# A change to a kernel

A Trainium2 kernel in raw Bass. Each change is traced through the code before it is run; then its result is given, and at the end why.

## The inputs

From the reference program:

~~~python
D_MODEL = 1024
BATCH = 1
SEQ = 1024
DEPTH = 2
HEAD_DIM = 64
RET_HEADS = 8
NSA_HEADS = 8
NSA_KV_GROUPS = 2
NSA_GROUP_SIZE = NSA_HEADS // NSA_KV_GROUPS
RET_W = RET_HEADS * HEAD_DIM
NSA_W = NSA_HEADS * HEAD_DIM
NSA_KV_W = NSA_KV_GROUPS * HEAD_DIM
N_BRANCHES = 3
EVEN_IN_W = 4 * RET_W + NSA_W + 2 * N_BRANCHES * NSA_KV_W + NSA_HEADS * N_BRANCHES
RET_CHUNK = 128
CMP_STRIDE = 16
CMP_BLOCK = 2 * CMP_STRIDE
CMP_HIDDEN = 128
SEL_BLOCK = 64
TOP_N = 8
WINDOW = 256
NSA_QBLOCK = 64
CONV_WIDTH = 3
N_GROUPS = 4
EXPERTS_PER_GROUP = 8
N_EXPERTS = N_GROUPS * EXPERTS_PER_GROUP
TOP_K_IN_GROUP = 2
D_EXPERT = 256
MOE_ROW_BLOCK = 256
N_EVEN = (DEPTH + 1) // 2
N_ODD = DEPTH // 2
RMS_EPS = 1e-6
NEG_INF = -1e30
F32 = jnp.float32
kernel_name = "hybrid_retention_nsa_shortconv_hmoe"
_drawn_inputs = setup_inputs
def setup_inputs(seed: int = 0) -> dict:
    key = jax.random.key(seed)
    k = jax.random.split(key, 24)
    nrm = lambda kk, shape, sc: jax.random.normal(kk, shape, F32) * sc
    d = HEAD_DIM
    return {
        "x": nrm(k[0], (BATCH, SEQ, D_MODEL), 1.0),
        "mix_norm_g": 1.0 + nrm(k[1], (DEPTH, D_MODEL), 0.02),
        "ffn_norm_g": 1.0 + nrm(k[2], (DEPTH, D_MODEL), 0.02),
        "ev_w_in": nrm(k[3], (N_EVEN, D_MODEL, EVEN_IN_W), D_MODEL ** -0.5),
        "ev_cmp_pe": nrm(k[4], (N_EVEN, 2, CMP_BLOCK, d), 0.1),
        "ev_w_cmp1": nrm(k[5], (N_EVEN, 2, CMP_BLOCK * d, CMP_HIDDEN), (CMP_BLOCK * d) ** -0.5),
        "ev_w_cmp2": nrm(k[6], (N_EVEN, 2, CMP_HIDDEN, d), CMP_HIDDEN ** -0.5),
        "ev_q_norm_g": 1.0 + nrm(k[7], (N_EVEN, d), 0.02),
        "ev_k_norm_g": 1.0 + nrm(k[8], (N_EVEN, N_BRANCHES, d), 0.02),
        "ev_ret_norm_g": 1.0 + nrm(k[9], (N_EVEN, d), 0.02),
        "ev_w_out": nrm(k[10], (N_EVEN, RET_W + NSA_W, D_MODEL), (RET_W + NSA_W) ** -0.5),
        "od_w_in": nrm(k[11], (N_ODD, D_MODEL, 3 * D_MODEL), D_MODEL ** -0.5),
        "od_conv_w": nrm(k[12], (N_ODD, CONV_WIDTH, D_MODEL), CONV_WIDTH ** -0.5),
        "od_conv_b": nrm(k[13], (N_ODD, D_MODEL), 0.01),
        "od_w_out": nrm(k[14], (N_ODD, D_MODEL, D_MODEL), D_MODEL ** -0.5),
        "moe_wg_group": nrm(k[15], (DEPTH, D_MODEL, N_GROUPS), D_MODEL ** -0.5),
        "moe_bg_group": nrm(k[16], (DEPTH, N_GROUPS), 0.01),
        "moe_wg_expert": nrm(k[17], (DEPTH, D_MODEL, N_EXPERTS), D_MODEL ** -0.5),
        "moe_bg_expert": nrm(k[18], (DEPTH, N_EXPERTS), 0.01),
        "moe_w_gate": nrm(k[19], (DEPTH, N_EXPERTS, D_MODEL, D_EXPERT), D_MODEL ** -0.5),
        "moe_w_up": nrm(k[20], (DEPTH, N_EXPERTS, D_MODEL, D_EXPERT), D_MODEL ** -0.5),
        "moe_w_down": nrm(k[21], (DEPTH, N_EXPERTS, D_EXPERT, D_MODEL), D_EXPERT ** -0.5),
    }
def setup_inputs(seed=0):
    import zlib
    import numpy as np
    out = dict(_drawn_inputs(seed))
    spreads = {}
    factors = {'ev_q_norm_g': 3.473, 'ev_k_norm_g': 3.525, 'od_conv_b': 3.837, 'moe_bg_group': 3.819}
    for name, (base, spread) in spreads.items():
        noise = np.random.default_rng([zlib.crc32(name.encode()), seed]).standard_normal(out[name].shape)
        drawn = base * np.exp(spread * noise) if base else spread * noise
        out[name] = __import__('jax').numpy.asarray(drawn.astype(out[name].dtype))
    for name, factor in factors.items():
        out[name] = (out[name] * factor).astype(out[name].dtype)
    return out
~~~

## The kernel

This version passes the check below. Parts that the changes do not touch are left out, as marked.

~~~python
import numpy as np
import concourse.bass as bass
from concourse import mybir
from contextlib import ExitStack
F32 = mybir.dt.float32
F32R = mybir.dt.float32r
BF16 = mybir.dt.bfloat16
I32 = mybir.dt.int32
ALU = mybir.AluOpType
ACT = mybir.ActivationFunctionType
X = mybir.AxisListType.X
ds = bass.ds
P = 128
S = 1024
D = 1024
NT = S // P
# ... lines 17 to 20 left out
G = 2
R = NH // G
# ... lines 23 to 36 left out
NG = 4
EPG = 8
NE = NG * EPG
DE = 256
EPS = 1e-6
NEG = -1e30
COLS = 512
class Pool_:
# ... lines 45 to 59 left out
    def sb(self, name, shape, dt=F32, side=None):
        return self.ctx.enter_context(self.nc.sbuf_tensor(f"{self.name}_{name}", shape, dt, side=side))
    def sb_twice(self, name, shape, dt=F32R, side="right"):
        with self.nc.sbuf_tensor(f"{self.name}_{name}", shape, dt, side=side) as first:
            pass
        return first, self.sb(name + "_again", shape, F32, side=side)
    def ps(self, name, shape, dt=F32):
        return self.ctx.enter_context(self.nc.psum_tensor(f"{self.name}_{name}", shape, dt))
    def sem(self, name):
        self.used.append(self.nc.alloc_semaphore(f"{self.name}_{name}"))
        return self.used[-1]
    def sems(self, name, n=2):
        return [self.sem(f"{name}{j}") for j in range(n)]
def row_of(vec, n=P):
    return bass.AP(tensor=vec.tensor, offset=vec.offset, ap=[[0, n]] + [list(x) for x in vec.ap])
def warm_up(pe, bank, a, b, n=18):
    for _ in range(n):
        pe.matmul(bank, a, b, start=True, stop=True)
# ... lines 78 to 102 left out
class Split:
# ... lines 104 to 116 left out
    def tokens(self):
        first, n = 2 * KT * 2 * DE + 2 * DE // P * D, 2 * KT * P
        return [self.all[:, first + j * n:first + (j + 1) * n].rearrange("p (u k n) -> p u k n", u=2, k=KT) for j in range(2)]
class FirstWeights:
# ... lines 121 to 123 left out
        self.loaded = m.sems("first_loaded", 4)
    def load(self, sp, b):
        for c in range(2):
            at = slice(c * (KT // 2), (c + 1) * (KT // 2))
            sp.dma_start(self.raw[b][:, at, :], self.w_k[:, at, b * COLS:(b + 1) * COLS]).then_inc(self.loaded[2 * b + c], 16)
def project_and_retain(nc, name, src, gain, w, width, out, ret_gain, con, y_out, cst, region, ahead):
# ... lines 130 to 132 left out
    XS, BANKS = 3, 3
    PAIRS = RH // 2
    VALUES, GATE, QUERIES = 2, 3, 4
    with Pool_(nc, name) as m:
# ... lines 137 to 144 left out
        eps = m.sb("eps", [P, 1])
# ... lines 146 to 161 left out
        ps = m.ps("ps", [P, BANKS, COLS])
        ps_t = [t[:].rearrange("p a b n -> p (a b) n") for t in (ps_a, ps_s)]
        ps_y = ps_a[:].rearrange("p a b n -> p a (b n)")
        gain_loaded, eps_ready = m.sem("gain_loaded"), m.sem("eps_ready")
# ... lines 166 to 184 left out
        with nc.Block(no_gpsimd_drain=True) as block:
# ... lines 186 to 314 left out
            def _(dve):
                def low(b, c):
                    at, n = slice(c * HALF, (c + 1) * HALF), wide[b]
                    dve.wait_ge(hi_ready[c], b + 1)
                    dve.tensor_tensor(w_lo[:, b % 2, at, 0:n], raw[:, c, :, 0:n],
                                      w_hi[:, b % 2, at, 0:n].bitcast(F32), ALU.subtract).then_inc(lo_ready[c], 1)
# ... lines 321 to 478 left out
NOWHERE = 4 * S
EXPERT_BUFFERS = 4
class ExpertData:
    def __init__(self, m, w_gate, w_up, w_down, region):
# ... lines 483 to 485 left out
        self.piece_hi, self.piece_lo = m.sems("piece_hi", 3), m.sems("piece_lo", 3)
# ... lines 487 to 498 left out
    def take_rest(self, m):
        lent = len(self.gu)
        gu = m.sb("w_gu", [P, EXPERT_BUFFERS - lent, 2, KT, DE])
        down = m.sb("w_d", [P, EXPERT_BUFFERS - lent, DE // P, D])
        self.later_rows = m.sb("xg", [P, EXPERT_BUFFERS - 2, D])[:] if self.lent_rows is None else self.lent_rows
# ... lines 504 to 506 left out
        self.lent = lent
# ... lines 508 to 513 left out
                     self.w_down[ds(e, 1), :, :].rearrange("a (p k) n -> p (a k) n", k=DE // P)
                     ).then_inc(self.down_loaded[buffer], 16)
# ... lines 516 to 528 stand in the diff
            in_offset=bass.IndirectOffsetOnAxis(ap=self.idx[:, e, 0:1], axis=0),
            bounds_check=last_token, oob_is_err=False).then_inc(self.gathered[e % EXPERT_BUFFERS], 16)
def project_and_route(nc, name, xT_hi, xT_lo, ahead, residual, stream_out, gain, w_group, b_group, w_expert, b_expert,
                      xn_dram, table, gates, most, cst, data, lists, rows=None):
    NL = NG + NE
    HALF = KT // 2
    CB = D // COLS
    RS = 3
    with Pool_(nc, name) as m:
        raw = ahead.raw
        if rows is not None:
            attended, retained, x_hi, x_lo, mixer = rows
            retained_loaded = m.sems("retained_loaded", NT)
            x_turned, x_high, x_low = m.sem("x_turned"), m.sem("x_high"), m.sem("x_low")
# ... lines 543 to 545 left out
        hT = m.sb("hT", [P, 2, KT, P])
# ... lines 547 to 550 left out
        eps = m.sb("eps", [P, 1])
        ssq, root, rstd = (m.sb(n, [P, NT]) for n in ("ssq", "root", "rstd"))
# ... lines 553 to 572 stand in the diff
        multiplied, h_ready, summed, rooted, normed = (
            m.sem(n) for n in ("multiplied", "h_ready", "summed", "rooted", "normed"))
# ... lines 575 to 583 stand in the diff
                if rows is not None:
                    for t in range(NT):
                        sp.dma_start(retained[:, t, :], mixer[t * P:(t + 1) * P, :]).then_inc(retained_loaded[t], 16)
                else:
                    ahead.load(sp, 1)
# ... lines 589 to 597 left out
                sp.dma_start(wr[:, :, 0:NG], w_group.rearrange("(k p) n -> p k n", p=P)).then_inc(consts_loaded, 16)
                sp.dma_start(wr[:, :, NG:NL], w_expert.rearrange("(k p) n -> p k n", p=P)).then_inc(consts_loaded, 16)
                sp.dma_start(gains_T[:], gain.rearrange("(k p) -> p k", p=P), allow_slow_non_contiguous=True
                             ).then_inc(consts_loaded, 16)
                sp.dma_start(bias[:, 0:NG], row_of(b_group)).then_inc(consts_loaded, 16)
                sp.dma_start(bias[:, NG:NL], row_of(b_expert)).then_inc(consts_loaded, 16)
                sp.wait_ge(filled, 1)
                sp.dma_start(table.rearrange("(p r) c -> p (r c)", p=P), nowhere[:]).then_inc(cleared, 16)
                for t in range(NT):
# ... lines 607 to 616 left out
                    if rows is not None and t == NT - 2:
                        sp.wait_ge(x_turned, NT)
# ... lines 619 to 630 left out
            def _(pool):
                pool.memset(nowhere[:], NOWHERE).then_inc(filled, 1)
                pool.iota(codes[:, :, :, 0], pattern=[[0, 2], [P, NT]], base=0, channel_multiplier=1)
# ... lines 634 to 656 stand in the diff
                    b, c = divmod(p, 2)
                    at = slice(c * HALF, (c + 1) * HALF)
                    act.wait_ge(raw_loaded[p], 16)
                    act.activation(w_hi[:, b, at, :], raw[b][:, at, :], ACT.Copy).then_inc(w_high, 1)
                def squares(t):
# ... lines 662 to 664 left out
                    act.activation(xn[:, t % 2, :], h[:, t % RS, :], ACT.Square, accum_out=ssq[:, t:t + 1]).then_inc(summed, 1)
                    act.wait_ge(summed, t + 1)
                    act.activation(root[:, t:t + 1], ssq[:, t:t + 1], ACT.Sqrt, bias=eps[:], scale=1.0 / D).then_inc(rooted, 1)
                def take_turned(t):
# ... lines 669 to 671 left out
                    act.activation(hT[:, t % 2, :, :], ps_t[:], ACT.Copy).then_inc(hT_ready, 1)
                def take_rows(t):
                    act.wait_ge(x_turned, t + 1)
# ... lines 675 to 687 left out
                act.wait_ge(eps_ready, 1)
# ... lines 689 to 694 left out
                for piece in range(3):
                    act.wait_ge(*((data.down_loaded[0], 16) if piece == 2 else (data.gu_loaded[0], 32)))
                    act.activation(data.parts[piece][0], data.raw(piece, 0), ACT.Copy).then_inc(data.piece_hi[piece], 1)
# ... lines 698 to 703 stand in the diff
                    b, c = divmod(p, 2)
                    at = slice(c * HALF, (c + 1) * HALF)
                    dve.wait_ge(w_high, p + 1)
                    dve.tensor_tensor(w_lo[:, b, at, :], raw[b][:, at, :], w_hi[:, b, at, :].bitcast(F32), ALU.subtract
                                      ).then_inc(w_low, 1)
                def add_residual(t, b):
                    at = slice(b * COLS, (b + 1) * COLS)
# ... lines 711 to 713 left out
                    dve.tensor_tensor(h[:, t % RS, at], ps_o[:, t % 2, at], h[:, t % RS, at], ALU.add).then_inc(h_ready, 1)
                def norm(t):
                    dve.wait_ge(rooted, t + 1)
                    dve.reciprocal(rstd[:, t:t + 1], root[:, t:t + 1])
                    dve.drain()
                    dve.scalar_tensor_tensor(xn[:, t % 2, :].rearrange("q (k p) -> q p k", k=KT),
# ... lines 720 to 733 stand in the diff
                    dve.scalar_tensor_tensor(lg_t, ps_l[:, t % 2, 0:NL], rstd[:, t:t + 1], bias[:], ALU.mult, ALU.add
                                             ).then_inc(logits_out, 1)
# ... lines 736 to 772 stand in the diff
                                      ).then_inc(x_low, 1)
                dve.memset(eps[:], EPS).then_inc(eps_ready, 1)
                low(0)
                if rows is not None:
                    rest_of_rows(0)
# ... lines 778 to 783 stand in the diff
                    if t:
                        norm(t - 1)
# ... lines 786 to 789 left out
                    if t:
                        choose_group(t - 1)
# ... lines 792 to 804 stand in the diff
                dve.tensor_copy(most[:], most_f[:])
                dve.wait_ge(exps, 2)
                dve.tensor_reduce(gsum, e4[:], X, ALU.add)
                dve.drain()
                dve.scalar_tensor_tensor(least, e2, 1.0, gsum, ALU.add, ALU.mult)
                dve.drain()
                dve.reciprocal(gates[:, 0:NT], least)
# ... lines 812 to 818 stand in the diff
            @block.tensor
            def _(pe):
                def multiply(t, b, half):
                    if half == 0 and t >= 2:
                        pe.wait_ge(h_ready, 2 * (t - 2) + b + 1)
                    cols = slice(b * COLS, (b + 1) * COLS)
# ... lines 825 to 837 left out
                def turn_rows(t):
# ... lines 839 to 844 left out
                    last.then_inc(x_turned, 1)
# ... lines 846 to 853 left out
                def router(t):
# ... lines 855 to 857 left out
                    for k in range(KT):
                        last = pe.matmul(ps_l[:, t % 2, 0:NL], hT[:, t % 2, k, :], wr[:, k, :], start=(k == 0), stop=(k == KT - 1))
                    last.then_inc(logits, 1)
# ... lines 861 to 870 stand in the diff
                else:
                    warm_up(pe, ps_o[:, 1, 0:COLS], xT_hi[:, 0, 0:P], xT_hi[:, 0, 0:COLS], 12)
                for t in range(NT):
# ... lines 874 to 881 left out
                    if t == 1:
                        pe.wait_ge(wr_ready, 1)
                        pe.wait_ge(bf_ready, 1)
# ... lines 885 to 899 stand in the diff
    def load(self, sp, tiles):
        for t in tiles:
            sp.dma_start(self.rows[:, t, :], self.src[t * P:(t + 1) * P, :]).then_inc(self.loaded[t], 16)
    def load_again(self, sp, loaded):
        for t in range(NT):
            sp.dma_start(self.rows[:, t, :], self.src[t * P:(t + 1) * P, :]).then_inc(loaded, 16)
def experts(nc, name, data, lists, slots, most, ident, following):
    U, B = 8, EXPERT_BUFFERS
    STEPS = NE // U
    with Pool_(nc, name) as m:
# ... lines 910 to 914 left out
        ps_x = m.ps("ps_x", [P, KT, P])
        ps_h = m.ps("ps_h", [P, 2, 2 * DE])
        ps_t = m.ps("ps_t", [P, 2, 2 * P])
        ps_y = m.ps("ps_y", [P, D])
        xg, gu_loaded, down_loaded = data.xg, data.gu_loaded, data.down_loaded
        HALF = KT // 2
# ... lines 921 to 927 stand in the diff
        x_hi_ready, x_lo_ready, silu_ready = m.sem("x_hi_ready"), m.sem("x_lo_ready"), m.sem("silu_ready")
        hid_ready = m.sems("hid_ready")
# ... lines 930 to 958 left out
        with nc.Block(no_gpsimd_drain=True) as block:
            @block.sync
            def _(sp):
                def load_weights(expert, u, split):
                    sp.wait_ge(piece_lo[SECOND], split)
                    data.load_gate_up(sp, expert, u % B)
                    sp.wait_ge(piece_lo[DOWN], split)
                    data.load_down(sp, expert, u % B)
                def round_(w, i):
                    n = w * STEPS + i
                    for u in range(U):
                        split = sp.snap(n * U + (u - B + 1))
# ... lines 971 to 976 stand in the diff
                    load_weights(u, u, u - B + 1)
# ... lines 978 to 982 left out
                for piece in (SECOND, DOWN):
                    sp.wait_ge(piece_lo[piece], NE - B + 1)
                following.load(sp, range(NT - 2))
                for e in range(2):
                    sp.wait_ge(x_turned[e], NE // B)
                following.load(sp, range(NT - 2, NT))
                def landed():
                    for t in range(NT):
                        sp.wait_ge(following.loaded[t], 16)
# ... lines 992 to 997 left out
            def _(pool):
                last_token, last_slot = pool.to_reg(S - 1), pool.to_reg(2 * S - 1)
                full = fullest(pool)
                def gather(w, e):
                    pool.wait_ge(x_turned[e % B], w * (NE // B) + e // B)
                    pool.sem_inc(apart, 1)
                    lists.gather(pool, e, xg[e % B], last_token)
                def scatter(w, e):
                    pool.wait_ge(y_out, w * NE + (e + 1))
                    pool.sem_inc(apart, 1)
                    pool.indirect_dma_start(
                        out=slots, out_offset=bass.IndirectOffsetOnAxis(ap=idx[:, e, 1:2], axis=0),
# ... lines 1010 to 1018 stand in the diff
                        gather(w, e)
                def rest(w):
                    for e in range(NE):
                        if e + B < NE:
                            gather(w, e + B)
# ... lines 1024 to 1032 left out
                def landed():
                    for t in range(NT - 2, NT):
                        pool.wait_ge(following.loaded[t], 16)
                later_waves(pool, full, wave, landed)
            @block.tensor
            def _(pe):
                def turn_x(n, u):
                    pe.wait_ge(gathered[u % B], 16 * uses(n, u) + 16)
                    pe.wait_ge(x_lo_ready, n * U + u)
                    for k in range(KT):
                        last = pe.transpose(ps_x[:, k, :], xg[u % B][:, k * P:(k + 1) * P], ident[:])
                    last.then_inc(x_turned[u % B], 1)
# ... lines 1045 to 1060 left out
                def down(n, u, hi=d_hi, lo=d_lo):
                    pe.wait_ge(h_lo_ready, n * U + (u + 1))
                    pe.wait_ge(piece_lo[DOWN], n * U + (u + 1))
                    pe.wait_ge(y_out, n * U + u)
                    for half in range(D // COLS):
                        at = slice(half * COLS, (half + 1) * COLS)
# ... lines 1067 to 1069 left out
                                                 start=(k == 0 and j == 0), stop=(k == DE // P - 1 and j == 2))
                    last.then_inc(piece_used[DOWN], 1)
# ... lines 1072 to 1079 stand in the diff
                    gate_up(*this, SECOND)
                    if following:
                        turn_x(*following)
# ... lines 1083 to 1088 left out
            def _(act):
                def high(n, u, piece):
                    if piece == FIRST:
                        act.wait_ge(gu_loaded[u % B], 32 * uses(n, u) + 32)
                    if piece == DOWN:
                        act.wait_ge(down_loaded[u % B], 16 * uses(n, u) + 16)
                    act.wait_ge(piece_used[piece], n * U + u)
                    act.activation(data.parts[piece][0], data.raw(piece, u % B), ACT.Copy).then_inc(piece_hi[piece], 1)
                def high_last(n, u):
                    act.wait_ge(down_loaded[u % B], 16 * uses(n, u) + 16)
                    act.wait_ge(piece_used[FIRST], n * U + (u + 1))
                    act.activation(last_down[0], data.raw(DOWN, u % B), ACT.Copy).then_inc(piece_hi[DOWN], 1)
                def tokens(n, u):
                    act.wait_ge(x_turned[u % B], uses(n, u) + 1)
                    act.activation(x_hi[:, u % 2, :, :], ps_x[:], ACT.Copy).then_inc(x_hi_ready, 1)
                def gate(n, u):
                    act.wait_ge(piece_used[SECOND], n * U + (u + 1))
                    act.wait_ge(hid_ready[u % 2], n * (U // 2) + u // 2)
                    act.activation(silu[:, u % 2, :], ps_h[:, u % 2, 0:DE], ACT.Silu).then_inc(silu_ready, 1)
                def hidden(n, u):
                    act.wait_ge(h_turned, n * U + (u + 1))
                    act.wait_ge(piece_used[DOWN], n * U + (u - 1) if u else n * U)
                    act.activation(h_hi[:, u % 2, :, :], ps_t[:, u % 2, :], ACT.Copy).then_inc(h_hi_ready, 1)
                def rows_out(n, u):
                    act.wait_ge(piece_used[DOWN], n * U + (u + 1))
                    act.wait_ge(scattered[(u - 2) % U], 16 * (n + (u >= 2)))
                    act.activation(y[:, u % 2, :], ps_y[:], ACT.Copy).then_inc(y_out, 1)
                def start(n):
                    if not isinstance(n, int):
                        act.wait_ge(piece_used[DOWN], n * U)
                        for piece in range(3):
# ... lines 1120 to 1127 stand in the diff
                    if following:
                        high(*following, FIRST)
# ... lines 1130 to 1132 left out
                    if following:
                        tokens(*following)
# ... lines 1135 to 1143 left out
            def _(dve):
                def low(n, u, piece):
                    dve.wait_ge(piece_hi[piece], n * U + (u + 1))
                    hi, lo = data.parts[piece]
                    dve.tensor_tensor(lo, data.raw(piece, u % B), hi.bitcast(F32), ALU.subtract).then_inc(piece_lo[piece], 1)
                def low_last(n, u):
                    dve.wait_ge(piece_hi[DOWN], n * U + (u + 1))
                    hi, lo = last_down
                    dve.tensor_tensor(lo, data.raw(DOWN, u % B), hi.bitcast(F32), ALU.subtract).then_inc(piece_lo[DOWN], 1)
                def tokens(n, u):
                    dve.wait_ge(x_hi_ready, n * U + (u + 1))
                    dve.tensor_tensor(x_lo[:, u % 2, :, :], ps_x[:], x_hi[:, u % 2, :, :].bitcast(F32), ALU.subtract
                                      ).then_inc(x_lo_ready, 1)
                def product(n, u):
                    dve.wait_ge(silu_ready, n * U + (u + 1))
                    dve.tensor_tensor(hid[:, u % 2, :].rearrange("q (k p) -> q p k", p=P),
                                      silu[:, u % 2, :].rearrange("q (p k) -> q p k", p=P),
                                      ps_h[:, u % 2, DE:2 * DE].rearrange("q (p k) -> q p k", p=P), ALU.mult
                                      ).then_inc(hid_ready[u % 2], 1)
                def hidden(n, u):
                    dve.wait_ge(h_hi_ready, n * U + (u + 1))
                    dve.tensor_tensor(h_lo[:, u % 2, :, :], ps_t[:, u % 2, :].rearrange("p (k n) -> p k n", k=DE // P),
# ... lines 1166 to 1177 stand in the diff
                    if following:
                        low(*following, FIRST)
                    else:
                        low_last(*this)
                    product(*this)
                    if following:
# ... lines 1184 to 1190 stand in the diff
def constants(nc, cst, block):
    @block.gpsimd
    def _(pool):
        pool.memset(cst.ident[:], 0.0)
        pool.memset(cst.ones[:], 1.0)
        pool.iota(cst.iota_i[:, 0, :], pattern=[[1, 64]], base=0, channel_multiplier=0)
        pool.iota(cst.iota_i[:, 1, :], pattern=[[1, 64]], base=-64, channel_multiplier=0)
        pool.drain()
        pool.affine_select(out=cst.ident[:], in_=cst.ident[:], compare_op=ALU.not_equal, fill=1.0, base=0,
                           pattern=[[-1, P]], channel_multiplier=1)
        pool.affine_select(out=cst.before[:], in_=cst.ones[:], compare_op=ALU.is_gt, fill=0.0, base=0,
                           pattern=[[1, P]], channel_multiplier=-1)
# ... lines 1203 to 1205 left out
def mix_and_conv(nc, name, ahead_rows, slots, gates, gain, mix_out, cst, w, conv_w, conv_b, zT_hi, zT_lo, z_places, ahead, region):
    PARTS = (1, 2, 0)
    YA = 4
    with Pool_(nc, name) as m:
# ... lines 1210 to 1221 left out
        eps = m.sb("eps", [P, 1])
# ... lines 1223 to 1227 left out
        ps = m.ps("ps", [P, 3, S])
        ps_t = m.ps("ps_t", [P, KT, P])
        ya_loaded = m.sems("ya_loaded", YA)
        gain_loaded, eps_ready, stored = m.sem("gain_loaded"), m.sem("eps_ready"), m.sem("stored")
# ... lines 1232 to 1238 left out
        with nc.Block() as block:
# ... lines 1240 to 1314 left out
            def _(dve):
# ... lines 1316 to 1334 left out
                def low(i, j):
                    dve.wait_ge(hi_ready[j], i + 1)
                    here = raw_0 if isinstance(i, int) and i == 0 else raw
                    dve.tensor_tensor(w_lo[:, j, :, :], here[:, j, :, :], w_hi[:, j, :, :].bitcast(F32),
                                      ALU.subtract).then_inc(lo_ready[j], 1)
# ... lines 1340 to 1379 left out
            def _(pe):
# ... lines 1381 to 1397 left out
                first, second = range(KT // 2), range(KT // 2, KT)
# ... lines 1399 to 1416 left out
def shape_constants():
# ... lines 1418 to 1420 left out
    pos = np.arange(P, dtype=f)
# ... lines 1422 to 1436 left out
        self.proj, self.loaded = proj, m.sems("head_rows_loaded", NT)
# ... lines 1438 to 1440 left out
def prepare_attention(nc, name, proj, q_gain, k_gains, pe, w1, w2, cst, con, keep, ahead):
# ... lines 1442 to 1446 left out
    BATCH = NT // BATCHES
    N = BATCH * NH
    with Pool_(nc, name) as m:
# ... lines 1450 to 1457 left out
        eps = m.sb("eps", [P, 1])
# ... lines 1459 to 1471 left out
        best = m.sb("best", [P, BATCH * G, 8])
        pT = m.sb("pT", [P, 2, NH // 2, P])
        bank = m.ps("bank", [P, 8, COLS])
# ... lines 1475 to 1482 left out
        ps_o = [bank[:, u, :] for u in (2, 7)]
# ... lines 1484 to 1489 left out
        eps_ready, gains_ready, masks_ready, n_squared, n_summed, n_rooted, rows_added, n_ready = (
            m.sem(n) for n in ("eps_ready", "gains_ready", "masks_ready", "n_squared", "n_summed", "n_rooted", "rows_added",
                               "n_ready"))
        n_turned, q_taken, q_taken_2, k_taken = (m.sem(n) for n in ("n_turned", "q_taken", "q_taken_2", "k_taken"))
        x_turned, xb_ready, h_done, hid_ready = (m.sem(n) for n in ("x_turned", "xb_ready", "h_done", "hid_ready"))
# ... lines 1495 to 1501 left out
        with nc.Block(no_gpsimd_drain=True) as block:
# ... lines 1503 to 1627 left out
            def _(dve):
# ... lines 1629 to 1669 left out
                def maximum(b):
# ... lines 1671 to 1858 left out
def sparse_attend(nc, name, cst, keep, ahead):
# ... lines 1860 to 1892 left out
    with Pool_(nc, name) as m:
# ... lines 1894 to 1898 left out
        low = m.sb("low", [P, 2, 2, R])
# ... lines 1900 to 1904 left out
        ps_o = m.ps("ps_o", [P, 2, COLS])
# ... lines 1906 to 1912 left out
        with nc.Block() as block:
            @block.tensor
            def _(pe):
# ... lines 1916 to 1920 left out
                def job(n, b, hs):
# ... lines 1922 to 1933 left out
                    for i, h in enumerate(hs):
                        for a in range(first, t + 1, COLS // P):
# ... lines 1936 to 1945 left out
                            last = pe.matmul(ps_m[:, q % 2, bank, 0:k * P], QP[0:TOP, u, g * R + h, :],
                                             KP[0:TOP, b, g, a * P:(a + k) * P], start=not masks, stop=True,
                                             skip_group_check=True)
# ... lines 1949 to 1955 left out
                def score(n, i):
# ... lines 1957 to 1972 left out
                    for mask in masks:
                        pe.matmul(out, keep.ident_b[:], mask.unsqueeze(1).to_broadcast([P, R, P]), start=True, stop=False,
                                  skip_group_check=True)
                    at = slice(j * P, (j + 1) * P)
                    pe.matmul(out, KP[0:ALL, b, g, at], QP[0:ALL, u, heads(g), :], start=not masks, stop=False,
                              skip_group_check=True)
                    pe.matmul(out, KB[:, b, g, at], QB[:, u, heads(g), :], start=False, stop=True,
                              skip_group_check=True).then_inc(scored, 1)
                def weigh(n, i):
# ... lines 1982 to 1988 left out
                    for h in range(R):
                        last = pe.matmul(ps_o[:, b, h * P:(h + 1) * P], prob[:, c % 4, h * P:(h + 1) * P],
                                         keep.v_all[:, v_at:v_at + P], start=(j == first_tile(t, b) and h == 0), stop=(j == t),
                                         skip_group_check=True)
# ... lines 1993 to 2268 left out
        self.ident, self.ones, self.before = (m.sb(n, [P, P]) for n in ("ident", "ones", "before"))
        self.iota, self.iota_i = m.sb("iota", [P, 64]), m.sb("iota_i", [P, 2, 64], I32)
        self.from_64 = m.sb("from_64", [P, 64])
# ... lines 2272 to 2288 left out
~~~

## The check

Each version is built for the chip and then run in the instruction-level simulator with its race detector on. The run must end, and the outputs must be finite and agree with the reference within bounds. A version can fail by a data race, a semaphore race, a deadlock, NaN or inf, wrong values, a read of memory that it has not written, or a refusal by the build. The simulator fills memory that was never written with NaN and refuses most reads of bytes that still belong to an earlier tile.

## Change 1, to the kernel above

~~~diff
--- before.py
+++ after.py
@@ -516,13 +516,13 @@
 class Lists:
     def __init__(self, m, table, xn_dram):
         self.idx = m.sb("idx", [P, NE, 2], I32)
-        self.loaded = m.sem("idx_loaded")
+        self.loaded, self.ready, self.listed = m.sem("idx_loaded"), m.sem("idx_ready"), m.sem("idx_listed")
         self.gathered = m.sems("gathered", EXPERT_BUFFERS)
         self.table = table.rearrange("(s e) c -> s e c", e=NE)
         self.xn_dram = xn_dram
     def load(self, pool, w):
         pool.dma_start(self.idx[:], self.table[ds(w * P, P), :, :]).then_inc(self.loaded, 16)
-        pool.wait_ge(self.loaded, w * 16 + 16)
+        pool.wait_ge(self.loaded, w * 16)
     def gather(self, pool, e, rows, last_token):
         pool.indirect_dma_start(
             out=rows, out_offset=None, in_=self.xn_dram,
@@ -553,20 +553,26 @@
         nowhere = m.sb("nowhere", [P, NE * CAP * 2 // P], I32)
         codes = m.sb("codes", [P, 2, NT, 2], I32)
         dest = m.sb("dest", [P, 2, NT], I32)
-        dest_f = m.sb("dest_f", [P, 2, NT])
+        rank, code = m.sb("rank", [P, 2, NT]), m.sb("code", [P, 2, NT])
+        places, places_i = m.sb("places", [P, P]), m.sb("places_i", [P, P], I32)
+        placed_at = m.sb("placed_at", [P, 2, 2, P])
+        two_of, e_at, e_f = m.sb("two_of", [P, NT, 8]), m.sb("e_at", [P, NT, 8], mybir.dt.uint32), m.sb("e_f", [P, NT, 2])
+        later_half, listing = m.sb("later_half", [P, NE]), m.sb("listing", [P, NE])
         before_b, ones_b = m.sb("before_b", [P, P], BF16), m.sb("ones_b", [P, P], BF16)
         lg = m.sb("lg", [P, NT, NL])
         v4, t4, e4 = (m.sb(n, [P, NT, NG]) for n in ("v4", "t4", "e4"))
-        em, v32, pos = (m.sb(n, [P, NT, NE]) for n in ("em", "v32", "pos"))
-        chosen = m.sb("chosen", [P, 2, NT, NE])
+        em = m.sb("em", [P, NT, NE])
+        v32 = m.sb("v32", [P, 2, 2, NE])
+        chosen = m.sb("chosen", [P, 2, 2, NE])
         both = m.sb("both", [P, NT, NE], BF16)
         small = m.sb("small", [P, 8, NT])
-        top, gsum, best, second, e2, den, least = (small[:, j, :] for j in range(7))
+        top, gsum, e2, den, least = (small[:, j, :] for j in range(5))
         most_f = m.sb("most_f", [P, 1])
         ps_o = m.ps("ps_o", [P, 2, D])
         ps_t = m.ps("ps_t", [P, KT, P])
         ps_l = m.ps("ps_l", [P, 2, COLS // 2])
         ps_c = m.ps("ps_c", [P, 2, COLS // 2])
+        ps_i = ps_c[:, 1, P:P + NE]
         raw_loaded = ahead.loaded
         w_high, w_low, consts_loaded = m.sem("w_high"), m.sem("w_low"), m.sem("consts_loaded")
         res_loaded, h_stored, xn_stored = m.sems("res_loaded", RS), m.sems("h_stored", RS), m.sems("xn_stored", 2)
@@ -575,9 +581,10 @@
         turned, hT_ready, logits, logits_out = (m.sem(n) for n in ("turned", "hT_ready", "logits", "logits_out"))
         wr_ready = m.sem("wr_ready")
         picked, counted, counts_out, dest_ready = (m.sem(n) for n in ("picked", "counted", "counts_out", "dest_ready"))
-        eps_ready, bf_ready, filled, cleared, coded, listed = (
-            m.sem(n) for n in ("eps_ready", "bf_ready", "filled", "cleared", "coded", "listed"))
+        eps_ready, bf_ready, filled, cleared, places_ready = (
+            m.sem(n) for n in ("eps_ready", "bf_ready", "filled", "cleared", "places_ready"))
         shifted, exps = m.sem("shifted"), m.sem("exps")
+        placed, some_listed, list_taken = m.sem("placed"), m.sem("some_listed"), m.sem("list_taken")
         with nc.Block(no_gpsimd_drain=True) as block:
             @block.sync
             def _(sp):
@@ -634,23 +641,29 @@
                 pool.iota(codes[:, :, :, 1], pattern=[[S, 2], [P, NT]], base=0, channel_multiplier=1)
                 pool.tensor_copy(before_b[:], cst.before[:])
                 pool.tensor_copy(ones_b[:], cst.ones[:]).then_inc(bf_ready, 1)
+                pool.iota(places_i[:], pattern=[[1, P]], base=0, channel_multiplier=0)
+                pool.drain()
+                pool.tensor_copy(places[:], places_i[:])
+                pool.tensor_scalar(code[:], codes[:, :, :, 1], -float(NOWHERE), None, ALU.add).then_inc(places_ready, 1)
                 last_token = pool.to_reg(S - 1)
                 pool.wait_ge(w_low, 2 * CB)
                 pool.memset(data.first_rows, 0.0)
                 pool.drain()
                 pool.wait_ge(cleared, 16)
-                for t in range(NT):
+                def to_table(t):
                     pool.wait_ge(dest_ready, t + 1)
                     for c in range(2):
                         pool.indirect_dma_start(
                             out=table, out_offset=bass.IndirectOffsetOnAxis(ap=dest[:, c, t:t + 1], axis=0),
-                            in_=codes[:, c, t, :], in_offset=None).then_inc(listed, 16)
-                pool.wait_ge(listed, 16 * 2 * NT)
-                lists.load(pool, 0)
+                            in_=codes[:, c, t, :], in_offset=None).then_inc(lists.listed, 16)
+                for t in range(NT - 1):
+                    to_table(t)
                 for s in range(2):
                     pool.wait_ge(xn_stored[s], 16 * (NT // 2))
+                pool.wait_ge(lists.ready, 1)
                 for e in range(2):
                     lists.gather(pool, e, data.xg[e], last_token)
+                to_table(NT - 1)
             @block.scalar
             def _(act):
                 def high(p):
@@ -698,6 +711,7 @@
                 act.wait_ge(shifted, 1)
                 act.activation(e4[:], t4[:], ACT.Exp).then_inc(exps, 1)
                 act.activation(e2, den, ACT.Exp).then_inc(exps, 1)
+                act.activation(small[:, 5, 0:1], eps[:], ACT.Silu)
             @block.vector
             def _(dve):
                 def low(p):
@@ -720,14 +734,6 @@
                                              h[:, t % RS, :].rearrange("q (p k) -> q p k", k=KT), rstd[:, t:t + 1],
                                              gains[:].rearrange("q (p k) -> q p k", k=KT),
                                              ALU.mult, ALU.mult).then_inc(normed, 1)
-                def lowest(t, values, maximum, n, v):
-                    dve.scalar_tensor_tensor(v, values, maximum[:, t:t + 1], cst.from_64[:, 0:n], ALU.is_equal, ALU.mult)
-                    dve.drain()
-                    dve.tensor_reduce(least[:, t:t + 1], v, X, ALU.min)
-                    dve.drain()
-                def one_hot(t, out, values, maximum, n, v):
-                    lowest(t, values, maximum, n, v)
-                    return dve.tensor_scalar(out, v, least[:, t:t + 1], None, ALU.is_equal)
                 def choose_group(t):
                     lg_t, v4_t, em_t = lg[:, t, :], v4[:, t, :], em[:, t, :]
                     dve.wait_ge(logits, t + 1)
@@ -736,37 +742,60 @@
                     dve.drain()
                     dve.tensor_reduce(top[:, t:t + 1], lg_t[:, 0:NG], X, ALU.max)
                     dve.drain()
-                    lowest(t, lg_t[:, 0:NG], top, NG, v4_t)
+                    dve.scalar_tensor_tensor(v4_t, lg_t[:, 0:NG], top[:, t:t + 1], cst.from_64[:, 0:NG], ALU.is_equal, ALU.mult)
+                    dve.drain()
+                    dve.tensor_reduce(least[:, t:t + 1], v4_t, X, ALU.min)
+                    dve.drain()
                     dve.tensor_scalar(v4_t, v4_t, least[:, t:t + 1], NEG, ALU.not_equal, ALU.mult)
                     dve.drain()
                     dve.tensor_tensor(em_t.rearrange("p (g e) -> p g e", g=NG),
                                       lg_t[:, NG:NL].rearrange("p (g e) -> p g e", g=NG),
                                       v4_t.unsqueeze(2).to_broadcast([P, NG, EPG]), ALU.add)
                 def choose_experts(t):
-                    em_t, v_t = em[:, t, :], v32[:, t, :]
-                    dve.drain()
-                    dve.tensor_reduce(best[:, t:t + 1], em_t, X, ALU.max)
-                    dve.drain()
-                    one_hot(t, chosen[:, 0, t, :], em_t, best, NE, v_t)
-                    dve.drain()
-                    dve.scalar_tensor_tensor(em_t, chosen[:, 0, t, :], 2 * NEG, em_t, ALU.mult, ALU.add)
-                    dve.drain()
-                    dve.tensor_reduce(second[:, t:t + 1], em_t, X, ALU.max)
-                    dve.drain()
-                    one_hot(t, chosen[:, 1, t, :], em_t, second, NE, v_t)
-                    dve.drain()
-                    dve.tensor_tensor(both[:, t, :], chosen[:, 0, t, :], chosen[:, 1, t, :], ALU.add).then_inc(picked, 1)
+                    em_t = em[:, t, :]
+                    dve.drain()
+                    if t >= 2:
+                        dve.wait_ge(some_listed, t - 1)
+                    dve.max(two_of[:, t, :], em_t)
+                    dve.drain()
+                    dve.max_index(e_at[:, t, :], two_of[:, t, :], em_t)
+                    dve.drain()
+                    dve.tensor_copy(e_f[:, t, :], e_at[:, t, 0:2])
+                    dve.drain()
+                    dve.tensor_scalar(chosen[:, 0, t % 2, :], cst.iota[:, 0:NE], e_f[:, t, 0:1], None, ALU.is_equal)
+                    dve.drain()
+                    dve.scalar_tensor_tensor(both[:, t, :], cst.iota[:, 0:NE], e_f[:, t, 1:2], chosen[:, 0, t % 2, :],
+                                             ALU.is_equal, ALU.add).then_inc(picked, 1)
+                    dve.tensor_scalar(chosen[:, 1, t % 2, :], cst.iota[:, 0:NE], e_f[:, t, 1:2], None, ALU.is_equal)
+                    dve.drain()
                 def place(t):
                     dve.wait_ge(counted, t + 1)
-                    dve.scalar_tensor_tensor(pos[:, t, :], ps_c[:, 0, 0:NE], float(NE), cst.iota[:, 0:NE], ALU.mult, ALU.add
-                                             ).then_inc(counts_out, 1)
-                    dve.drain()
                     for c in range(2):
-                        dve.tensor_tensor(v32[:, t, :], chosen[:, c, t, :], pos[:, t, :], ALU.mult)
-                        dve.drain()
-                        dve.tensor_reduce(dest_f[:, c, t:t + 1], v32[:, t, :], X, ALU.add)
-                        dve.drain()
-                    dve.tensor_copy(dest[:, :, t], dest_f[:, :, t]).then_inc(dest_ready, 1)
+                        last = dve.scalar_tensor_tensor(v32[:, c, t % 2, :], ps_c[:, 0, 0:NE], 1.0, chosen[:, c, t % 2, :], ALU.mult, ALU.mult,
+                                                        accum_out=rank[:, c, t:t + 1])
+                    last.then_inc(counts_out, 1)
+                    dve.drain()
+                    if t >= 2:
+                        dve.wait_ge(some_listed, t - 1)
+                    for c in range(2):
+                        dve.tensor_scalar(placed_at[:, c, t % 2, :], places[:], rank[:, c, t:t + 1], code[:, c, t:t + 1],
+                                          ALU.is_equal, ALU.mult).then_inc(placed, 1)
+                    dve.scalar_tensor_tensor(dest[:, :, t], rank[:, :, t], float(NE), e_f[:, t, :], ALU.mult, ALU.add
+                                             ).then_inc(dest_ready, 1)
+                def take_list(t):
+                    dve.wait_ge(some_listed, t + 1)
+                    if t == 0:
+                        dve.tensor_copy(listing[:], ps_i).then_inc(list_taken, 1)
+                    else:
+                        dve.tensor_tensor(listing[:], ps_i, listing[:], ALU.add).then_inc(list_taken, 1)
+                    dve.drain()
+                def first_lists():
+                    take_list(NT - 1)
+                    dve.tensor_scalar(later_half[:], listing[:], float(S - NOWHERE), -float(S), ALU.is_ge, ALU.mult)
+                    dve.drain()
+                    dve.scalar_tensor_tensor(lists.idx[:, :, 0], listing[:], float(NOWHERE), later_half[:], ALU.add, ALU.add
+                                             ).then_inc(lists.ready, 1)
+                    dve.tensor_scalar(lists.idx[:, :, 1], listing[:], float(NOWHERE), None, ALU.add)
                 def rest_of_rows(t):
                     dve.wait_ge(x_high, t + 1)
                     dve.tensor_tensor(x_lo[:, t % 2, :, :], ps_t[:], x_hi[:, t % 2, :, :].bitcast(F32), ALU.subtract
@@ -778,6 +807,7 @@
                 for p in range(1, 2 * CB):
                     low(p)
                 dve.wait_ge(consts_loaded, 16 * 6)
+                dve.wait_ge(places_ready, 1)
                 dve.tensor_tensor(wr[:], wr[:], gains_T[:].unsqueeze(2).to_broadcast([P, KT, NL]), ALU.mult).then_inc(wr_ready, 1)
                 for t in range(NT):
                     add_residual(t, 0)
@@ -792,13 +822,17 @@
                     add_residual(t, 1)
                     if t:
                         choose_experts(t - 1)
+                    if t >= 2:
+                        take_list(t - 2)
                 norm(NT - 1)
                 place(NT - 2)
                 choose_group(NT - 1)
+                take_list(NT - 2)
                 choose_experts(NT - 1)
                 place(NT - 1)
+                first_lists()
                 dve.tensor_tensor(t4[:], lg[:, :, 0:NG], top.unsqueeze(2).to_broadcast([P, NT, NG]), ALU.subtract)
-                dve.tensor_tensor(den, second, best, ALU.subtract).then_inc(shifted, 1)
+                dve.tensor_tensor(den, two_of[:, :, 1], two_of[:, :, 0], ALU.subtract).then_inc(shifted, 1)
                 dve.wait_ge(counted, NT + 1)
                 dve.tensor_reduce(most_f[:], ps_c[:, 1, 0:NE], X, ALU.max)
                 dve.drain()
@@ -812,7 +846,7 @@
                 dve.drain()
                 dve.tensor_tensor(gates[:, NT:2 * NT], e2, gates[:, 0:NT], ALU.mult)
                 dve.drain()
-                for piece in range(3):
+                for piece in range(2):
                     hi, lo = data.parts[piece]
                     dve.wait_ge(data.piece_hi[piece], 1)
                     dve.tensor_tensor(lo, data.raw(piece, 0), hi.bitcast(F32), ALU.subtract).then_inc(data.piece_lo[piece], 1)
@@ -861,10 +895,16 @@
                 def count(t):
                     pe.wait_ge(picked, t + 1)
                     pe.wait_ge(counts_out, t)
+                    pe.wait_ge(list_taken, t)
                     for j in range(t + 1):
                         last = pe.matmul(ps_c[:, 0, 0:NE], before_b[:] if j == 0 else ones_b[:], both[:, t - j, :],
                                          start=(j == 0), stop=(j == t))
                     last.then_inc(counted, 1)
+                def list_places(t):
+                    pe.wait_ge(placed, 2 * t + 2)
+                    for c in range(2):
+                        last = pe.matmul(ps_i, placed_at[:, c, t % 2, :], chosen[:, c, t % 2, :], start=(c == 0), stop=(c == 1))
+                    last.then_inc(some_listed, 1)
                 if rows is not None:
                     warm_up(pe, ps_o[:, 1, 0:P], cst.ident[:], cst.ident[:], 24)
                     turn_rows(0)
@@ -885,15 +925,20 @@
                     if t:
                         router(t - 1)
                     multiply(t, 1, 0)
+                    if t >= 2:
+                        list_places(t - 2)
                     multiply(t, 1, 1)
                 turn(NT - 1)
                 count(NT - 2)
                 router(NT - 1)
+                list_places(NT - 2)
                 count(NT - 1)
-                pe.wait_ge(counts_out, NT)
+                list_places(NT - 1)
+                pe.wait_ge(list_taken, NT)
                 for t in range(NT):
                     last = pe.matmul(ps_c[:, 1, 0:NE], ones_b[:], both[:, t, :], start=(t == 0), stop=(t == NT - 1))
                 last.then_inc(counted, 1)
+                warm_up(pe, ps_o[:, 0, 0:COLS], cst.ident[:], hT[:, (NT - 2) % 2, 0:COLS // P, :].rearrange("p k n -> p (k n)"), 8)
 class NextRows:
     def __init__(self, m, name, src, region):
         self.src, self.rows, self.loaded = src, region.stream_rows(), m.sems(name, NT)
@@ -921,7 +966,7 @@
         FIRST, SECOND, DOWN = range(3)
         last_down = data.split.last_down()
         done, finished, reloaded = m.sb("done", [P, 1]), m.sem("finished"), m.sem("reloaded")
-        zeroed, x_turned = m.sem("zeroed"), m.sems("x_turned", B)
+        x_turned = m.sems("x_turned", B)
         gathered, idx = lists.gathered, lists.idx
         scattered = m.sems("scattered", U)
         piece_hi, piece_lo, piece_used = data.piece_hi, data.piece_lo, m.sems("piece_used", 3)
@@ -971,6 +1016,8 @@
                         expert = sp.snap(i * U + u)
                         load_weights(expert, u, split)
                 for u in range(data.lent, B):
+                    if u == data.lent:
+                        sp.wait_ge(gathered[1], 16)
                     data.load_gate_up(sp, u, u)
                     data.load_down(sp, u, u)
                 for u in range(B, U):
@@ -1010,9 +1057,11 @@
                         in_=y[:, e % 2, :], in_offset=None,
                         bounds_check=last_slot, oob_is_err=False).then_inc(scattered[e % U], 16)
                 def begin():
-                    pool.wait_ge(zeroed, 1)
+                    pool.memset(data.later_rows, 0.0)
+                    pool.drain()
                     for e in range(2, B):
                         gather(0, e)
+                    pool.wait_ge(lists.listed, 16 * 2 * NT)
                 def begin_again(w):
                     lists.load(pool, w)
                     for e in range(B):
@@ -1072,8 +1121,8 @@
                 def start(n):
                     turn_x(n, 0)
                     gate_up(n, 0, FIRST)
+                    turn_x(n, 1)
                     gate_up(n, 0, SECOND)
-                    turn_x(n, 1)
                 def step(this, last, following):
                     gate_up(*this, FIRST)
                     turn_h(*last)
@@ -1120,8 +1169,8 @@
                             high(n, 0, piece)
                     tokens(n, 0)
                     high(n, 1, FIRST)
+                    tokens(n, 1)
                     gate(n, 0)
-                    tokens(n, 1)
                     high(n, 1, SECOND)
                 def step(this, last, following):
                     hidden(*last)
@@ -1166,12 +1215,13 @@
                                       h_hi[:, u % 2, :, :].bitcast(F32), ALU.subtract).then_inc(h_lo_ready, 1)
                 def start(n):
                     if not isinstance(n, int):
-                        for piece in range(3):
+                        for piece in range(2):
                             low(n, 0, piece)
                     tokens(n, 0)
                     low(n, 1, FIRST)
+                    tokens(n, 1)
                     product(n, 0)
-                    tokens(n, 1)
+                    low(n, 0, DOWN)
                     low(n, 1, SECOND)
                 def step(this, last, following):
                     hidden(*last)
@@ -1184,7 +1234,6 @@
                         tokens(*following)
                         low(*following, SECOND)
                         low(*this, DOWN)
-                dve.memset(data.later_rows, 0.0).then_inc(zeroed, 1)
                 rounds(dve, start, step, lambda last: hidden(*last))
                 dve.drain()
                 dve.memset(done[:], 0.0).then_inc(finished, 1)
~~~

### Trace

1. Hunks in order:
- `Lists`: new semaphores `ready` and `listed`; `load` waits for `w * 16`.
- Route allocations: `rank`, `code`, `places`, `placed_at`, `two_of`, `e_at`, `e_f`, `listing`, two-slot `chosen` and `v32`, and `ps_i` inside `ps_c`.
- Semaphores `places_ready`, `placed`, `some_listed`, `list_taken`.
- Pool: new constants; the last table write moves behind two gathers.
- ACT: a Silu into `small[:, 5, 0:1]`.
- DVE: top two by `max`/`max_index`, new `place`, `take_list`, `first_lists`; only two pieces split.
- PE: `list_places`, further waits, a closing `warm_up`.
- Experts: SP waits on `gathered[1]`; Pool clears `later_rows`; the second token turn moves earlier; `low(n, 0, DOWN)` moves into `start`.

2. Does `pool.wait_ge(self.loaded, w * 16)` let a gather read an unfilled list? `lists.load(pool, 0)` is gone. Wave 1's load is the first and brings the count to 16, and the wait is 16. Wave 2 waits for 32 after two loads. A complete DMA adds 16, so each wait covers its own load. The odd-looking constant is exact.

3. Who writes wave 0's `idx`? `first_lists` writes column 0 and increments `lists.ready`; Pool waits for 1 before its first gather. Column 1 has no increment of its own, but DVE drains follow it before `shifted`-dependent work ends, and a scatter waits for `y_out`, far behind DVE's expert work. Both columns precede their readers.

4. Values: `code = c*1024 + t*128 + p - 4096`. A match `places == rank` puts it in the row's rank column, and the matmul with `chosen` puts it at [rank, expert]. For c=0, token 5 gives -4091: below -3072, so idx0 = 5 and idx1 = 5. For c=1, it gives -3067: `later_half` is -1024, idx0 = 5, idx1 = 1029. An empty place gives 0: idx0 = 3072 and idx1 = 4096, past bounds 1023 and 2047, hence skipped. A rank of 128 or more matches no place and is left for the table. These integers are exact in fp32.

5. Expert choice: the group mask adds -1e30 outside the group and 0 inside. `max` gives the best eight; the first two lie in the group's eight experts. `max_index` is drained, then copied to fp32. `both` is the sum of two one-hots. `den` takes second minus best, as before. `dest` is rank times 32 plus index, in matching [P, 2] views. Nothing here changes meaning.

6. PSUM. `ps_c` takes 2 x 256 x 4 = 2048 bytes, one bank, so the counts, the totals and `ps_i` share it. The Trainium skill's PSUM page says a first matmul clears the bank's written bits, and two engines must not touch one bank and quadrant at once. Can groups interleave? PE issues each whole group in order: `count`, then `list_places`. No open sum is crossed.

7. Can DVE read this bank while PE writes? At t=0: `count(0)` ends; `place(0)` reads, increments `counts_out`, drains, then raises `placed` to 2. `list_places(0)` waits for 2. `take_list(0)` waits for `some_listed` 1. `count(1)` waits for `list_taken` 1. At t=4, `list_places(4)` waits for 10 and `count(5)` for `list_taken` 5. Last: `list_places(7)` waits for 16, the totals wait for `list_taken` 8, and their DVE read waits for `counted` 9. The accesses alternate strictly.

8. Two-slot reuse. `choose_experts(3)` waits for `some_listed` 2, so `list_places(1)` has read slot 1. `place(3)` waits for 2 as well before rewriting `placed_at` slot 1. At t=7 both wait for 6, covering tile 5. At t=0 and 1 there is no earlier user. `chosen[:, 1]` is written after `picked`, but drained before `place` uses it or raises `placed`.

9. Deadlock at trip 7: PE's `list_places(5)` needs `place(5)`, which needs `count(5)`. The exact loop positions of `count` and `place` are left out; the tail fixes `turn(7)`, `count(6)`, `router(7)`, `list_places(6)`, `count(7)`. DVE then runs `place(6)`, `choose_group(7)`, `take_list(6)`, `choose_experts(7)`, `place(7)`, `take_list(7)`. `count(6)` needs `list_taken` 6 from `take_list(5)` in trip 7; `count(7)` needs 7, which follows `list_places(6)`. The printed tail has no cycle.

10. `places_ready` covers `places` and `code`; the iota is drained before its copy, and `codes` is made before that drain. Silu writes row 5 while the named rows are 0 to 4. The closing warm-up reads `hT` slot 0 (tile 6), finished before `router(6)`, and writes `ps_o` slot 0, whose last DVE read preceded `h_ready` and the turn of tile 6. Its 512 fp32 columns fill one bank.

11. Is the first DOWN piece split once? Route leaves `piece_hi[DOWN]` at 1 and no longer makes the low part. Expert `start` runs `low(n, 0, DOWN)` for integer and register rounds alike, replacing the removed third piece. SP's reload of buffer 0 and PE's `down` both wait for `piece_lo[DOWN]` 1. One increment per expert remains.

12. Moved token turn: PE's `turn_x(n, 1)` waits for `x_lo_ready` n*8+1, from DVE `tokens(n, 0)`. ACT and DVE both moved `tokens(n, 1)` ahead of gate and product, so the orders agree. `high(n, 1, FIRST)` waits only for the first gate-up, issued before this turn. The unprinted gate-up waits cannot be checked, but no printed cycle appears.

13. `later_rows`: Pool clears, drains, then gathers experts 2 and 3, which replaces `zeroed`. SP's `gathered[1]` at 16 is met by expert 1; expert 5's gather needs `x_turned[1]`, itself behind that first gather.

14. `to_table(7)` is issued after the gathers, and the block has `no_gpsimd_drain=True`. Its source `codes` and offsets `dest` belong to route's allocations. `lists.listed` at 256 is awaited only in `begin`, after Pool's memset and gathers. Could expert allocations overwrite them first? `gathered[1]` does not prove the later table DMAs landed. The placement of both pools is left out, so an overlap is not shown. The DRAM table itself is safe: later waves read it after 256.

15. Forecast: arithmetic, bank hand-offs and counts close. The riskiest access is the late table write's source in released space; for the table contents, `pool.wait_ge(lists.listed, 16 * 2 * NT)` closes it, while the source's reuse stays possible but unproved. A pass is likelier than a data race.

Verdict before the run: it passes the check (chance of passing: 66 in 100).

### Result

The version passed the check.

## Why change 1 passed

A near version failed with a data race:

~~~text
PsumBankConflict: PSUM bank conflict (core 0): DVE READ(out0_ps_lc) and the earlier PE WRITE(out0_ps_lc) both use PSUM bank 6, partitions 0-31, and nothing orders them: the earlier instruction is PE instruction #3444 and engine DVE is only synchronized with PE instructions through #3436.
Prior Instruction I-7586 :  PE Matmult out=[dt.float32@out0_ps_lc_set+128:[[512, 128], [1, 36]]] in=[dt.float32@out0_wr_set+252:[[288, 128], [1, 36]], dt.float32@out0_hT_set+1920:[[2048, 128], [1, 128]]] start_tensor_calc=False stop_tensor_calc=True tile_size=(128, 128) tile_position=(0, 0)  update:S[out0_logits]++1
[cut]
~~~

From that version to this one (the hunks that bear on the fault; 4 others are left out):

~~~diff
--- before.py
+++ after.py
@@ -571,7 +571,7 @@
         ps_o = m.ps("ps_o", [P, 2, D])
         ps_t = m.ps("ps_t", [P, KT, P])
-        ps_lc = m.ps("ps_lc", [P, 4, P])
-        ps_l, ps_c = ps_lc[:, 0:2, :], ps_lc[:, 2:4, :]
-        ps_i = m.ps("ps_i", [P, COLS])[:, 0:NE]
+        ps_l = m.ps("ps_l", [P, 2, COLS // 2])
+        ps_c = m.ps("ps_c", [P, 2, COLS // 2])
+        ps_i = ps_c[:, 1, P:P + NE]
         raw_loaded = ahead.loaded
         w_high, w_low, consts_loaded = m.sem("w_high"), m.sem("w_low"), m.sem("consts_loaded")
@@ -783,11 +783,18 @@
                     dve.scalar_tensor_tensor(dest[:, :, t], rank[:, :, t], float(NE), e_f[:, t, :], ALU.mult, ALU.add
                                              ).then_inc(dest_ready, 1)
+                def take_list(t):
+                    dve.wait_ge(some_listed, t + 1)
+                    if t == 0:
+                        dve.tensor_copy(listing[:], ps_i).then_inc(list_taken, 1)
+                    else:
+                        dve.tensor_tensor(listing[:], ps_i, listing[:], ALU.add).then_inc(list_taken, 1)
+                    dve.drain()
                 def first_lists():
-                    dve.wait_ge(first_listed, NT)
-                    dve.tensor_scalar(later_half[:], ps_i, float(S - NOWHERE), -float(S), ALU.is_ge, ALU.mult)
-                    dve.drain()
-                    dve.scalar_tensor_tensor(lists.idx[:, :, 0], ps_i, float(NOWHERE), later_half[:], ALU.add, ALU.add
+                    take_list(NT - 1)
+                    dve.tensor_scalar(later_half[:], listing[:], float(S - NOWHERE), -float(S), ALU.is_ge, ALU.mult)
+                    dve.drain()
+                    dve.scalar_tensor_tensor(lists.idx[:, :, 0], listing[:], float(NOWHERE), later_half[:], ALU.add, ALU.add
                                              ).then_inc(lists.ready, 1)
-                    dve.tensor_scalar(lists.idx[:, :, 1], ps_i, float(NOWHERE), None, ALU.add)
+                    dve.tensor_scalar(lists.idx[:, :, 1], listing[:], float(NOWHERE), None, ALU.add)
                 def rest_of_rows(t):
                     dve.wait_ge(x_high, t + 1)
@@ -816,7 +823,10 @@
                     if t:
                         choose_experts(t - 1)
+                    if t >= 2:
+                        take_list(t - 2)
                 norm(NT - 1)
                 place(NT - 2)
                 choose_group(NT - 1)
+                take_list(NT - 2)
                 choose_experts(NT - 1)
                 place(NT - 1)
@@ -886,4 +896,5 @@
                     pe.wait_ge(picked, t + 1)
                     pe.wait_ge(counts_out, t)
+                    pe.wait_ge(list_taken, t)
                     for j in range(t + 1):
                         last = pe.matmul(ps_c[:, 0, 0:NE], before_b[:] if j == 0 else ones_b[:], both[:, t - j, :],
@@ -893,7 +904,6 @@
                     pe.wait_ge(placed, 2 * t + 2)
                     for c in range(2):
-                        last = pe.matmul(ps_i, placed_at[:, c, t % 2, :], chosen[:, c, t % 2, :], start=(t == 0 and c == 0),
-                                         stop=(t == NT - 1 and c == 1), skip_group_check=True)
-                    last.then_inc(first_listed, 1)
+                        last = pe.matmul(ps_i, placed_at[:, c, t % 2, :], chosen[:, c, t % 2, :], start=(c == 0), stop=(c == 1))
+                    last.then_inc(some_listed, 1)
                 if rows is not None:
                     warm_up(pe, ps_o[:, 1, 0:P], cst.ident[:], cst.ident[:], 24)
@@ -922,8 +932,8 @@
                 count(NT - 2)
                 router(NT - 1)
+                list_places(NT - 2)
                 count(NT - 1)
-                for t in range(NT - 2, NT):
-                    list_places(t)
-                pe.wait_ge(counts_out, NT)
+                list_places(NT - 1)
+                pe.wait_ge(list_taken, NT)
                 for t in range(NT):
                     last = pe.matmul(ps_c[:, 1, 0:NE], ones_b[:], both[:, t, :], start=(t == 0), stop=(t == NT - 1))
~~~

The easiest thing to break is PSUM bank sharing. `ps_o` fills four banks and `ps_t` two, so logits, counts and lists must fit in the remaining two. Here `ps_l = m.ps("ps_l", [P, 2, COLS // 2])` is 2048 bytes, one bank used only for logits. `ps_i = ps_c[:, 1, P:P + NE]` lies in the counts' bank.

The near version packed logits and counts into `ps_lc`, [P, 4, P] in fp32, also 2048 bytes. The message names a PE write of 36 columns, the router's NL, that increments `out0_logits`. DVE was synchronized only through #3436 and the write is #3444, eight matmuls later, one router's worth. Likely `place(0)` was reading counts while `router(1)` wrote slot 1. `counted` orders that read behind the counts only. Different columns do not help: the rule, in both the message and the PSUM skill page, goes by bank and quadrant.

Lists and counts may share because their accesses alternate. `list_places` waits for `placed`, raised after `place` has read. `pe.wait_ge(list_taken, t)` holds the next count until DVE has taken the list, and `pe.wait_ge(list_taken, NT)` holds the totals. Each list group now closes within its tile, and `listing` in SBUF carries the sum, so a later `start` destroys nothing.

The trace in hindsight. The forecast was right. Steps 6 and 7 decided it: `ps_c` is 2048 bytes, and `placed`, `counts_out` and `list_taken` alternate its users. The recounted waits hold: 10 and 5 at tile 4, then 16, 8 and 9 at the end. Step 12's "waits only for the first gate-up" leaves out that `high(n, 1, FIRST)` also waits for `gu_loaded[1]`. The gap is that no step asked whether `router` writes share a bank with DVE's count reads, which is the near version's fault; separate `ps_l` closes it. Step 9 rested on left-out loop positions, and step 12 on unprinted gate-up waits. In the simulator the pass settles those, and step 14's doubt about `codes` and `dest` being reused under the late table write showed no race. A chip was not run.

To carry over. When small PSUM tensors are packed to free a bank, list every reader and writer of each resulting bank, on PE, DVE and ACT, and find a wait in both directions for each pair on two engines, even where the columns are disjoint.
